# A change to a kernel

A Trainium2 kernel in raw Bass. Each change is traced through the code before it is run; then its result is given, and at the end why.

## The inputs

From the reference program:

~~~python
D_MODEL = 2048
BATCH = 1
SEQ = 256
DEPTH = 2
N_MIXERS = 3
EPS = 1e-6
SB_HEADS = 16
SB_HEAD_DIM = D_MODEL // SB_HEADS
SB_BLOCK = 128
GM_WIDTH = D_MODEL
GM_GROUPS = 16
GM_GROUP_DIM = GM_WIDTH // GM_GROUPS
GM_CHUNK = 128
RET_HEADS = 8
RET_QK_DIM = D_MODEL // RET_HEADS
RET_V_DIM = 2 * D_MODEL // RET_HEADS
RET_CHUNK = 128
ROPE_BASE = 10000.0
D_FF = -(-8 * D_MODEL // (3 * 256)) * 256
kernel_name = "hybrid_sb_gmlp_retention_trunk"
_drawn_inputs = setup_inputs
def setup_inputs(seed: int = 0) -> dict:
    key = jax.random.key(seed)
    ks = jax.random.split(key, 20)
    D, f32 = D_MODEL, jnp.float32
    n_sb = len(range(0, DEPTH, N_MIXERS))
    n_gm = len(range(1, DEPTH, N_MIXERS))
    n_ret = len(range(2, DEPTH, N_MIXERS))
    def w(k, shape, fan_in):
        return jax.random.normal(k, shape, f32) * (fan_in ** -0.5)
    def gain(k, shape):
        return 1.0 + 0.02 * jax.random.normal(k, shape, f32)
    return {
        "x": jax.random.normal(ks[0], (BATCH, SEQ, D), f32),
        "sb_norm": gain(ks[1], (n_sb, D)),
        "sb_w_qkv": w(ks[2], (n_sb, D, 3 * D), D),
        "sb_w_o": w(ks[3], (n_sb, D, D), D),
        "gm_norm": gain(ks[4], (n_gm, D)),
        "gm_w_in": w(ks[5], (n_gm, D, 2 * GM_WIDTH), D),
        "gm_v_norm": gain(ks[6], (n_gm, GM_WIDTH)),
        "gm_w_s": w(ks[7], (n_gm, GM_GROUPS, GM_CHUNK, GM_CHUNK), GM_CHUNK),
        "gm_b_s": 1.0 + 0.1 * jax.random.normal(ks[8], (n_gm, GM_GROUPS, GM_CHUNK), f32),
        "gm_w_o": w(ks[9], (n_gm, GM_WIDTH, D), GM_WIDTH),
        "ret_norm": gain(ks[10], (n_ret, D)),
        "ret_w_qkvg": w(ks[11], (n_ret, D, 6 * D), D),
        "ret_gn": gain(ks[12], (n_ret, 2 * D)),
        "ret_w_o": w(ks[13], (n_ret, 2 * D, D), 2 * D),
        "ffn_norm": gain(ks[14], (DEPTH, D)),
        "ffn_w_gate_up": w(ks[15], (DEPTH, D, 2 * D_FF), D),
        "ffn_w_down": w(ks[16], (DEPTH, D_FF, D), D_FF),
        "final_norm": gain(ks[17], (D,)),
    }
def setup_inputs(seed=0):
    import zlib
    import numpy as np
    out = dict(_drawn_inputs(seed))
    spreads = {}
    factors = {'sb_norm': 3.363,
     'gm_norm': 4.231,
     'gm_v_norm': 24.365,
     'ffn_norm': 3.083,
     'final_norm': 7.972,
     'gm_b_s': 2.741}
    for name, (base, spread) in spreads.items():
        noise = np.random.default_rng([zlib.crc32(name.encode()), seed]).standard_normal(out[name].shape)
        drawn = base * np.exp(spread * noise) if base else spread * noise
        out[name] = __import__('jax').numpy.asarray(drawn.astype(out[name].dtype))
    for name, factor in factors.items():
        out[name] = (out[name] * factor).astype(out[name].dtype)
    return out
~~~

## The kernel

This version passes the check below. Parts that the changes do not touch are left out, as marked.

~~~python
import concourse.bass as bass
from concourse import mybir
from contextlib import ExitStack
def hybrid_trunk(nc, x, sb_norm, sb_w_qkv, sb_w_o, gm_norm, gm_w_in, gm_v_norm, gm_w_s, gm_b_s, gm_w_o,
                 ffn_norm, ffn_w_gate_up, ffn_w_down, final_norm, out):
    f32 = mybir.dt.float32
    f32r = mybir.dt.float32r
    bf16 = mybir.dt.bfloat16
    ALU = mybir.AluOpType
    ACT = mybir.ActivationFunctionType
    AX = mybir.AxisListType
    P = 128
    Q = 32
    S, D = x.shape
    RT = S // P
    F = ffn_w_down.shape[1]
    CH = 512
    KD = D // P
    KF = F // P
    ND = D // CH
    NF = F // CH
    TC = CH // P
    A = (D - CH) // 2
    HEADS, DH = 16, D // 16
    HG = TC
    EPS = 1e-6
    SB_SCALE = float(DH) ** -0.5
    RING = 4
    LEAD = 3
    KP = 2
    PD = KD // KP
    PF = KF // KP
    assert PD % RING == 0 and 2 * PF % RING == 0
    AT_QKV = 0
    AT_SBO = AT_QKV + 3 * ND * PD
    AT_UP = [AT_SBO + ND * PD, 0]
    AT_DOWN = [AT_UP[0] + 2 * NF * PD, 0]
    AT_GMI = AT_DOWN[0] + ND * PF
    AT_GMO = AT_GMI + 2 * ND * PD
    AT_UP[1] = AT_GMO + ND * PD
    AT_DOWN[1] = AT_UP[1] + 2 * NF * PD
    PIECES = AT_DOWN[1] + ND * PF
    LATE = PD - TC // KP
    QK_FIRST = {15: (0, (0, 1)), 16: (0, (2, 3)), 17: (0, (4, 5)), 18: (0, (6, 7)), 19: (1, (0, 1)), 20: (1, (2,)),
                21: (1, (3, 4)), 22: (1, (5, 6)), 23: (1, (7,))}
    QK_ROUND = {PD * (1 + second) + 1 + n: (second, units) for second in range(2)
                for n, units in enumerate(((0, 1), (2,), (3,), (4,), (5,), (6,), (7,)))}
    PAIR = [(c, p) for ps in (range(LATE), range(LATE, PD)) for c in range(2) for p in ps]
    FIRST = PAIR + [(2, p) for p in range(PD)]
    SBO_PAIR = [(c, p) for c in range(2) for p in range(LATE)] + [(c, p) for p in range(LATE, PD) for c in range(2)]
    def half(v):
        return v % 2
    ctx = ExitStack()
    with ctx:
        def sb(name, shape, dt=f32):
            return ctx.enter_context(nc.sbuf_tensor(name, shape, dt))
        def sem(name):
            return ctx.enter_context(nc.semaphore(name))
        h = sb("h", [P, RT, D])
        xT = sb("xT", [P, KD, 2, S], f32r)
        xT_hi, xT_lo = xT[:, :, 0], xT[:, :, 1]
        raw = sb("raw", [P, RING, KP, CH])
        w_hi = sb("w_hi", [P, RING, KP, CH], f32r)
        w_lo = sb("w_lo", [P, RING, KP, CH], f32r)
# ... lines 65 to 85 left out
        HB = KF * S * 4
        def at(name, offset, shape, dt=f32):
            return nc.alloc_sbuf_tensor_at(name, shape, dt, offset=R0 + offset)
# ... lines 89 to 91 left out
        FREE = KD * S * 4
        CB = RT * CH * 4
# ... lines 94 to 98 left out
        ZW = 3 * P
        ZB = ZW * 4
# ... lines 101 to 113 left out
        acc = ctx.enter_context(nc.psum_tensor("acc", [P, 2 * RT * CH], f32))
        tp = [ctx.enter_context(nc.psum_tensor(f"tp{i}", [P, TC * S], f32)) for i in range(2)]
        raw_loaded = [sem(f"raw_loaded{i}") for i in range(RING)]
        hi_ready, lo_ready, used = sem("hi_ready"), sem("lo_ready"), sem("used")
# ... lines 118 to 120 left out
        x_loaded = [sem(f"x_loaded{c}") for c in range(ND)]
        x0_rest_loaded, w0_half_loaded = sem("x0_rest_loaded"), sem("w0_half_loaded")
        half_hi, half_lo, warm_filled = sem("half_hi"), sem("half_lo"), sem("warm_filled")
        n_turned = [sem(f"n{m}_turned") for m in range(4)]
        n_hi = [sem(f"n{m}_hi") for m in range(4)]
        n_lo = [sem(f"n{m}_lo") for m in range(4)]
# ... lines 127 to 150 left out
        rstd_r = [sem("rstd_r0"), sem("rstd_r1")]
        out_r0, out_act, out_dve, stored = sem("out_r0"), sem("out_act"), sem("out_dve"), sem("stored")
        block = ctx.enter_context(nc.Block())
        def fills(base, it, per, p):
            return base // RING + it * (per // RING) + p // RING + 1
        def acc_at(chunk, rt):
            return acc[:, bass.ds(half(chunk) * (RT * CH) + rt * CH, CH)]
        def acc_both(chunk):
            return acc[:, bass.ds(half(chunk) * (RT * CH), RT * CH)].rearrange("p (r n) -> p r n", r=RT)
        def tile(t, k):
            return t[:, bass.ds(k, 1), :].rearrange("p k t -> p (k t)")
        @block.sync
        def _(sp):
            def load_x(cs, done):
                sp.dma_start(h[:, :, cs], x[:, cs].rearrange("(r p) n -> p r n", p=P)).then_inc(done, 16)
            def load(base, it, per, p, src, k0):
                if not (base == 0 and isinstance(it, int) and it == 0 and p < RING):
                    sp.wait_ge(lo_ready, base + it * per + p - RING + 1)
                sp.dma_start(raw[:, p % RING], src[:, k0:k0 + KP, :]).then_inc(raw_loaded[p % RING], 16)
            qkv = sb_w_qkv[0].rearrange("(k p) n -> p k n", p=P)
            def first_round():
                for t, (sec, p) in enumerate(FIRST):
                    src = qkv[:, :, sec * D:sec * D + CH]
                    if t == 0:
                        sp.dma_start(raw[:, 0, 0:KP // 2], src[:, 0:KP // 2, :]).then_inc(w0_half_loaded, 16)
                        load_x(slice(0, CH // 2), x_loaded[0])
                        sp.dma_start(raw[:, 0, KP // 2:KP], src[:, KP // 2:KP, :]).then_inc(raw_loaded[0], 16)
                        load_x(slice(CH // 2, CH), x0_rest_loaded)
                        continue
                    if t in (2, 3, 5):
                        c = {2: 1, 3: 2, 5: 3}[t]
                        load_x(slice(c * CH, (c + 1) * CH), x_loaded[c])
                    load(AT_QKV, 0, 3 * PD, t, src, p * KP)
            def qkv_body(j):
                for sec in range(3):
                    src = qkv[:, :, bass.ds(j * CH + sec * D, CH)]
                    for p in range(PD):
                        load(AT_QKV, j, 3 * PD, sec * PD + p, src, p * KP)
            def square(base, w, first=0):
                src = w.rearrange("(k p) n -> p k n", p=P)
                with sp.Fori(first, w.shape[1] // CH) as c:
                    for p in range(PD):
                        load(base, c, PD, p, src[:, :, bass.ds(c * CH, CH)], p * KP)
# ... lines 194 to 232 left out
        def _(pool):
            for t, v in ((ident[:, :], 0.0), (below[:, :], 1.0), (upto[:, :], 1.0), (stop[:, :], 1.0),
                         (minus_half[:, :], -0.5), (left[:, ZW:ZW + 2], 1.0), (probT[:, :], 0.0)):
                nc.gpsimd.memset(t, v).then_inc(consts_filled, 1)
            pool.wait_ge(consts_filled, 7)
            def select(t, op, fill, base, pattern, mul):
                return nc.gpsimd.affine_select(out=t, in_=t, compare_op=op, fill=fill, base=base, pattern=pattern,
                                               channel_multiplier=mul)
            select(ident[:, :], ALU.not_equal, 1.0, 0, [[-1, P]], 1).then_inc(consts_ready, 1)
            select(below[:, :], ALU.is_gt, 0.0, 0, [[-1, P]], 1).then_inc(consts_ready, 1)
            select(upto[:, :], ALU.is_ge, 0.0, 0, [[1, P]], -1).then_inc(consts_ready, 1)
            select(stop[:, 0:P], ALU.is_ge, 0.0, 0, [[1, P]], -1).then_inc(consts_ready, 1)
            select(stop[:, P:3 * P], ALU.is_ge, 0.0, -P, [[1, 2 * P]], -1).then_inc(consts_ready, 1)
            for m, src in enumerate((ffn_norm[0], gm_norm[0], ffn_norm[1])):
                nc.gpsimd.dma_start(rows[m * KD:(m + 1) * KD, :],
                                    src.rearrange("(k p) -> k p", p=P)).then_inc(rows_loaded, 16)
            nc.gpsimd.dma_start(rows[3 * KD:4 * KD, :], gm_b_s[0]).then_inc(rows_loaded, 16)
            def power(m):
                pool.wait_ge(n_total[m], 1)
                nc.gpsimd.tensor_tensor(out=rstd[:, m, :], in0=total[:, m, :], in1=minus_half[:, :],
                                        op=ALU.pow).then_inc(n_rstd[m], 1)
            power(0)
            nc.gpsimd.dma_start(gain_bc[:, :], gm_v_norm[0:1, :].to_broadcast([P, D])).then_inc(vgain_loaded, 16)
            power(1)
            pool.wait_ge(used, AT_GMI)
            nc.gpsimd.dma_start(ws_raw[:, :, :], gm_w_s[0].rearrange("g t s -> t g s")).then_inc(ws_loaded, 16)
            power(2)
            power(5)
            pool.wait_ge(vn_ready, RT)
            nc.gpsimd.dma_start(gain_bc[:, :], final_norm[0:1, :].to_broadcast([P, D])).then_inc(fgain_loaded, 16)
            power(3)
            for r in range(RT):
                pool.wait_ge(total_r[r], 1)
                nc.gpsimd.tensor_tensor(out=rstd[:, 4, r:r + 1], in0=total[:, 4, r:r + 1],
                                        in1=minus_half[:, r:r + 1], op=ALU.pow).then_inc(rstd_r[r], 1)
        @block.scalar
        def _(act):
            act.dma_start(rows_first[:, :], sb_norm[0].rearrange("(k p) -> k p", p=P)).then_inc(first_loaded, 16)
            def split(base, it, per, p):
                act.wait_ge(raw_loaded[p % RING], 16 * fills(base, it, per, p))
                if not (base == 0 and isinstance(it, int) and it == 0 and p < RING):
                    act.wait_ge(used, base + it * per + p - RING + 1)
                nc.scalar.activation(w_hi[:, p % RING], raw[:, p % RING], ACT.Copy).then_inc(hi_ready, 1)
            def ahead(base, it, per, p):
                if not (base == AT_DOWN[1] and isinstance(it, int) and base + it * per + p + LEAD >= PIECES):
                    split(base, it, per, p + LEAD)
            def turned_gained(m, c, seen):
                act.wait_ge(n_turned[m], seen)
                for k in range(TC):
                    last = nc.scalar.activation(tile(xT_hi, c * TC + k),
                                                tp[0 if m or half(c) == 0 else 1][:, k * S:(k + 1) * S], ACT.Copy,
                                                scale=cols[:, bass.ds(c * TC + (m * KD + k), 1)])
                last.then_inc(n_hi[m], 1)
            def x_tiles_gained(ks, seen):
                act.wait_ge(n_turned[0], seen)
                for k in ks:
                    nc.scalar.activation(tile(xT_hi, k), tp[half(k // TC)][:, (k % TC) * S:(k % TC + 1) * S], ACT.Copy,
                                         scale=cols[:, k:k + 1]).then_inc(n_hi[0], 1)
            def split_half(p, n, done):
                ks = slice(n * KP // 2, (n + 1) * KP // 2)
                nc.scalar.activation(w_hi[:, p, ks], raw[:, p, ks], ACT.Copy).then_inc(done, 1)
            def squares(m, c, src):
                for r in range(RT):
                    last = nc.scalar.activation(junk[:, r], src[:, r], ACT.Square,
                                                accum_out=sumsq[:, m, r, bass.ds(c, 1)])
                last.then_inc(n_sq[m], 1)
            def carry(which, m, c):
                act.wait_ge(res_ready[which], c + 1)
                nc.scalar.activation(h[:, :, bass.ds(c * CH, CH)], res[:, :, :], ACT.Copy)
                squares(m, c, res)
            def norm_chunk(which, m, c):
                carry(which, m, c)
                turned_gained(m, c, c + 1)
            def q_or_k(j, sec, dst, done, t_end):
                act.wait_ge(used, AT_QKV + j * (3 * PD) + t_end)
                if not isinstance(j, int):
                    act.wait_ge(qk_turned, j * 2 - 1 + sec)
                for r in range(RT):
                    last = nc.scalar.activation(dst[:, r], acc_at(j * 3 + sec, r), ACT.Copy, scale=rstd[:, 0, r:r + 1])
                last.then_inc(done, 1)
            def qkT_copy(g, second):
                act.wait_ge(qk_turned, g * 2 + (1 + second))
                nc.scalar.activation((kT if second else qT)[:, :, :], (k_t if second else q_t)[:, :, :],
                                     ACT.Copy).then_inc(qkT_ready, 1)
            def v_scaled(j):
                act.wait_ge(used, AT_QKV + j * (3 * PD) + 3 * PD)
                for r in range(RT):
                    last = nc.scalar.activation(v_f[:, r], acc_at(j * 3 + 2, r), ACT.Copy, scale=rstd[:, 0, r:r + 1])
                last.then_inc(v_out, 1)
            def sigmoids(g, i):
                act.wait_ge(z_ready, g * HG + (i + 1))
                nc.scalar.activation(keep[:, :], tp[0][:, 0:ZW], ACT.Sigmoid, scale=-SB_SCALE)
                nc.scalar.activation(take[:, :], tp[0][:, 0:ZW], ACT.Sigmoid, scale=SB_SCALE).then_inc(sig_ready, 1)
            def probT_copy(g, i):
                act.wait_ge(pT_turned, i + 1)
                nc.scalar.activation(probT[:, :], tp[0][:, CH:CH + ZW], ACT.Copy).then_inc(pT_ready, 1)
            def probT_blocks(g, i, sources):
                if 0 in sources:
# ... lines 331 to 341 left out
            def o_high(g, i):
                act.wait_ge(o_ready, g * HG + (i + 1))
                nc.scalar.activation(tile(hid_hi, g * HG + i), tp[1][:, (i % 2) * CH:(i % 2) * CH + S],
                                     ACT.Copy).then_inc(o_hi, 1)
            def attention(g, t):
                if t == 1:
# ... lines 348 to 354 left out
                    if t == 9 + 4 * i:
                        o_high(g, i)
                    if t in (6 + 4 * i, 7 + 4 * i):
                        probT_blocks(g, i, ((0, 1), (2, 3))[t - 6 - 4 * i])
            act.wait_ge(w0_half_loaded, 16)
            split_half(0, 0, half_hi)
            act.wait_ge(rows_turned, 1)
            nc.scalar.activation(cols[:, 0:KD], tp[1][:, 0:KD], ACT.Copy).then_inc(cols_ready, 1)
            act.wait_ge(cols_ready, 1)
            x_tiles_gained((0, 1), 1)
            act.wait_ge(raw_loaded[0], 16)
            split_half(0, 1, hi_ready)
            x_tiles_gained((2, 3), 2)
            act.wait_ge(raw_loaded[1], 16)
            split_half(1, 0, half_hi)
            split_half(1, 1, hi_ready)
            x_tiles_gained((4, 5), 3)
            split(AT_QKV, 0, 3 * PD, 2)
            x_tiles_gained((6, 7), 3)
            def qkv_round(j, with_attention):
                for t in range(3 * PD):
                    if not with_attention and t == 1:
                        x_tiles_gained(range(2 * TC, 3 * TC), 4)
                    ahead(AT_QKV, j, 3 * PD, t)
                    if not with_attention:
                        if t == 8:
                            x_tiles_gained(range(3 * TC, 4 * TC), 5)
                        if 3 <= t < 3 + ND:
                            c = t - 3
                            if c:
                                act.wait_ge(n_sq[0], c)
                            if c == ND - 1:
                                act.wait_ge(x_loaded[c], 16)
                            squares(0, c, h[:, :, c * CH:(c + 1) * CH])
                        if t == 6:
                            act.wait_ge(rows_turned, 2)
                            nc.scalar.activation(cols[:, KD:5 * KD], tp[0][:, 0:4 * KD],
                                                 ACT.Copy).then_inc(cols_ready, 1)
                    if t == (PD - 1 if with_attention else PD + LATE - 1):
                        if not with_attention:
                            act.wait_ge(n_rstd[0], 1)
                        q_or_k(j, 0, q_s, q_out, t + 1)
                    if t == 2 * PD - 1:
                        q_or_k(j, 1, k_s, k_out, 2 * PD)
                    if t == 3 * PD - 1:
                        v_scaled(j)
                    if with_attention:
                        attention(j - 1, t)
# ... lines 403 to 406 left out
            for s in range(2 * PD):
# ... lines 408 to 419 left out
                if s == 2 * PD - 1:
                    norm_chunk(0, 1, 0)
            def residual_rest(which, m, base, first):
                with act.Fori(first, ND) as c:
                    for p in range(PD):
                        ahead(base, c, PD, p)
                        if p == 1:
                            carry(which, m, c - 1)
                        if p == 6:
                            turned_gained(m, c - 1, c)
            residual_rest(0, 1, AT_SBO, 2)
            def gate_silu(layer, i, pieces=PD):
                act.wait_ge(used, AT_UP[layer] + pieces + i * (2 * PD))
                for r in range(RT):
                    last = nc.scalar.activation(gate[:, r], acc_at(0, r), ACT.Silu,
                                                scale=rstd[:, 1 + 2 * layer, r:r + 1])
                last.then_inc(gate_ready[layer], 1)
            def hidden_high(layer, i):
                act.wait_ge(f_turned[layer], i + 1)
                nc.scalar.activation(hid_hi[:, bass.ds(i * TC, TC), :],
                                     tp[1][:, :].rearrange("p (k t) -> p k t", k=TC), ACT.Copy).then_inc(f_hi[layer], 1)
# ... lines 441 to 470 left out
            def gelu(c, dst, pieces=PD):
                act.wait_ge(used, AT_GMI + pieces + c * PD)
                for r in range(RT):
                    last = nc.scalar.activation(dst[r], acc_at(c, r), ACT.Gelu_apprx_tanh, scale=rstd[:, 2, r:r + 1])
                last.then_inc(gelu_ready, 1)
# ... lines 476 to 491 left out
            def y_high(c):
                act.wait_ge(y_turned, c + 1)
                nc.scalar.activation(hid_hi[:, bass.ds(c * TC, TC), :],
                                     tp[0][:, :].rearrange("p (k t) -> p k t", k=TC), ACT.Copy).then_inc(y_hi, 1)
            def u_chunk(c, carried):
                for p in range(PD):
                    ahead(AT_GMI + ND * PD, c, PD, p)
                    if p == 6 and carried:
                        y_high(c - 1)
                    if p == PD - 1:
                        gelu(c + ND, [u_s[:, r] for r in range(RT)])
# ... lines 503 to 511 left out
            def mean_squares(r, c):
                return nc.scalar.activation(junk[:, r], h[:, r, c * CH:(c + 1) * CH], ACT.Square, scale=float(D) ** -0.5,
                                            accum_out=sumsq[:, 4, r, c:c + 1])
            def final_squares(c):
                act.wait_ge(res_ready[3], c + 1)
                for r in range(RT):
                    last = mean_squares(r, c)
                last.then_inc(n_sq[4], 1)
# ... lines 520 to 531 left out
            act.wait_ge(rstd_r[1], 1)
            nc.scalar.activation(h[:, 1, A:D - CH], h[:, 1, A:D - CH], ACT.Copy, scale=rstd[:, 4, 1:2]).then_inc(out_act, 1)
            act.wait_ge(out_act, 1)
            act.dma_start(out.rearrange("(r p) n -> p r n", p=P)[:, 1, A:D - CH], h[:, 1, A:D - CH]).then_inc(stored, 16)
        @block.vector
        def _(dve):
            def split(base, it, per, p):
                dve.wait_ge(hi_ready, base + it * per + p + 1)
                nc.vector.tensor_tensor(w_lo[:, p % RING], raw[:, p % RING], w_hi[:, p % RING].bitcast(f32),
                                        ALU.subtract).then_inc(lo_ready, 1)
            def ahead(base, it, per, p):
                if not (base == AT_DOWN[1] and isinstance(it, int) and base + it * per + p + LEAD >= PIECES):
                    split(base, it, per, p + LEAD)
            def gained_low(m, c, seen):
                dve.wait_ge(n_hi[m], seen)
                for k in range(TC):
                    last = nc.vector.scalar_tensor_tensor(
                        out=tile(xT_lo, c * TC + k), in0=tp[0 if m or half(c) == 0 else 1][:, k * S:(k + 1) * S],
                        scalar=cols[:, bass.ds(c * TC + (m * KD + k), 1)], in1=tile(xT_hi, c * TC + k).bitcast(f32),
                        op0=ALU.mult, op1=ALU.subtract)
                last.then_inc(n_lo[m], 1)
            def x_tiles_low(ks):
                for k in ks:
                    dve.wait_ge(n_hi[0], k // 2 * 2 + 2)
                    nc.vector.scalar_tensor_tensor(
                        out=tile(xT_lo, k), in0=tp[half(k // TC)][:, (k % TC) * S:(k % TC + 1) * S],
                        scalar=cols[:, k:k + 1], in1=tile(xT_hi, k).bitcast(f32), op0=ALU.mult,
                        op1=ALU.subtract).then_inc(n_lo[0], 1)
            def split_half(p, n, ready, seen, done):
                ks = slice(n * KP // 2, (n + 1) * KP // 2)
                dve.wait_ge(ready, seen)
                nc.vector.tensor_tensor(w_lo[:, p, ks], raw[:, p, ks], w_hi[:, p, ks].bitcast(f32),
                                        ALU.subtract).then_inc(done, 1)
            def turn_res(p, ready, seen, done):
                units = ((0, 1), (2,), (3,), (4,), (5,), (6, 7))[p] if p < 6 else ()
                if p == 0:
                    dve.wait_ge(ready, seen)
                for n in units:
                    for b in (2 * (n % 2), 2 * (n % 2) + 1):
                        a = n // 2
                        last = nc.vector.transpose(
                            tp[0][b * Q:(b + 1) * Q, :].rearrange("p (k r q t) -> p k r q t", k=TC, r=RT, q=4)[:, :, :, a],
                            res[a * Q:(a + 1) * Q, :, :].rearrange("p r (k q c) -> p k r q c", k=TC, q=4)[:, :, :, b])
                if p == 5:
                    last.then_inc(done, 1)
            def mean_square(m, seen):
                dve.wait_ge(n_sq[m], seen)
                nc.vector.tensor_reduce(out=total[:, m, :], in_=sumsq[:, m], op=ALU.add, axis=AX.X).then_inc(n_step[m], 1)
                dve.wait_ge(n_step[m], 1)
                nc.vector.tensor_scalar(total[:, m, :], total[:, m, :], 1.0 / D, EPS, ALU.mult,
                                        ALU.add).then_inc(n_total[m], 1)
            def add_residual(which, chunk, seen, dst):
                dve.wait_ge(used, seen)
                nc.vector.tensor_tensor(dst, acc_both(chunk), h[:, :, bass.ds(chunk * CH, CH)],
                                        ALU.add).then_inc(res_ready[which], 1)
            def turn_x(c, units):
                if 0 in units:
                    dve.wait_ge(x_loaded[c], 16)
                    dve.wait_ge(n_lo[0], TC * (c - 1))
                for n in units:
                    for b in (2 * (n % 2), 2 * (n % 2) + 1):
                        a = n // 2
                        last = nc.vector.transpose(
                            tp[c % 2][b * Q:(b + 1) * Q, :].rearrange("p (k r q t) -> p k r q t", k=TC, r=RT,
                                                                       q=4)[:, :, :, a],
                            h[a * Q:(a + 1) * Q, :, c * CH:(c + 1) * CH].rearrange("p r (k q c) -> p k r q c", k=TC,
                                                                                   q=4)[:, :, :, b])
                if 7 in units:
                    last.then_inc(n_turned[0], 1)
# ... lines 601 to 624 left out
            def turn_blocks(g, i):
                dve.wait_ge(prob_ready, g * HG + (i + 1))
                if i:
                    dve.wait_ge(pT_ready, g * HG + i)
                nc.vector.transpose(prob_blk[:, :], prob[:, :]).then_inc(blocks_turned, 1)
            def o_low(g, i):
                dve.wait_ge(o_hi, g * HG + (i + 1))
                nc.vector.tensor_tensor(tile(hid_lo, g * HG + i), tp[1][:, (i % 2) * CH:(i % 2) * CH + S],
                                        tile(hid_hi, g * HG + i).bitcast(f32), ALU.subtract).then_inc(o_lo, 1)
            def attention(g, t):
                for i in range(HG):
                    if t == 5 + 4 * i:
                        break_stick(g, i)
                        turn_blocks(g, i)
                for i in range(HG):
                    if t == 9 + 4 * i:
                        o_low(g, i)
            nc.vector.memset(junk[:, :, :], 0.0).then_inc(warm_filled, 1)
            split_half(0, 0, half_hi, 1, half_lo)
            dve.wait_ge(cols_ready, 1)
            x_tiles_low((0, 1))
            split_half(0, 1, hi_ready, 1, lo_ready)
            x_tiles_low((2, 3))
            split_half(1, 0, half_hi, 2, half_lo)
            split_half(1, 1, hi_ready, 2, lo_ready)
            x_tiles_low((4, 5))
            split(AT_QKV, 0, 3 * PD, 2)
            x_tiles_low((6, 7))
            dve.wait_ge(consts_ready, 5)
            def qkv_round(j, with_attention):
                for t in range(3 * PD):
                    if t == 1 and not with_attention:
                        x_tiles_low(range(2 * TC, 3 * TC))
                    ahead(AT_QKV, j, 3 * PD, t)
                    if not with_attention:
                        if 2 <= t < 8:
                            turn_x(3, ((0, 1), (2,), (3,), (4,), (5,), (6, 7))[t - 2])
                        if t == 7:
                            mean_square(0, ND)
                        if t == 9:
                            x_tiles_low(range(3 * TC, 4 * TC))
                    if with_attention:
                        attention(j - 1, t)
                    qk = QK_ROUND if with_attention else QK_FIRST
                    if t in qk:
                        turn_qk(j, *qk[t])
# ... lines 671 to 674 left out
            for s in range(2 * PD):
# ... lines 676 to 684 left out
                if s == 2 * PD - 1:
                    gained_low(1, 0, 1)
                    dve.wait_ge(n_sq[1], 1)
                    add_residual(0, 1, AT_SBO + 2 * PD, res[:, :, :])
            def residual_rest(which, m, base, first):
                with dve.Fori(first, ND) as c:
                    for p in range(PD):
                        ahead(base, c, PD, p)
                        turn_res(p, res_ready[which], c, n_turned[m])
                        if p == 7:
                            gained_low(m, c - 1, c)
                        if p == PD - 1:
                            dve.wait_ge(n_sq[m], c)
                            add_residual(which, c, base + PD + c * PD, res[:, :, :])
            residual_rest(0, 1, AT_SBO, 2)
            def up_out(layer, i):
                dve.wait_ge(used, AT_UP[layer] + 2 * PD + i * (2 * PD))
                dve.wait_ge(gate_ready[layer], i + 1)
                for r in range(RT):
                    last = nc.vector.scalar_tensor_tensor(
                        out=res[:, r], in0=acc_at(1, r), scalar=rstd[:, 1 + 2 * layer, r:r + 1], in1=gate[:, r],
                        op0=ALU.mult, op1=ALU.mult)
                last.then_inc(f_res[layer], 1)
            def turn_hidden(layer, i, n):
                if n == 0:
                    dve.wait_ge(f_res[layer], i + 1)
                for b in (2 * (n % 2), 2 * (n % 2) + 1):
                    a = n // 2
                    last = nc.vector.transpose(
                        tp[1][b * Q:(b + 1) * Q, :].rearrange("p (k r q t) -> p k r q t", k=TC, r=RT, q=4)[:, :, :, a],
                        res[a * Q:(a + 1) * Q, :, :].rearrange("p r (k q c) -> p k r q c", k=TC, q=4)[:, :, :, b])
                if n == 7:
                    last.then_inc(f_turned[layer], 1)
            def hidden_low(layer, i):
                dve.wait_ge(f_hi[layer], i + 1)
                ks = bass.ds(i * TC, TC)
                nc.vector.tensor_tensor(hid_lo[:, ks, :], tp[1][:, :].rearrange("p (k t) -> p k t", k=TC),
                                        hid_hi[:, ks, :].bitcast(f32), ALU.subtract).then_inc(f_lo[layer], 1)
# ... lines 723 to 760 left out
            def v_stats(c):
                dve.wait_ge(gelu_ready, c + 1)
                for r in range(RT):
                    last = nc.vector.bn_stats(tile(stats[:, r], c), vn[:, r, bass.ds(c * CH, CH)])
                last.then_inc(stats_ready, 1)
# ... lines 766 to 776 left out
            def turn_ws(n):
                a, b = n // 4, n % 4
                last = nc.vector.transpose(wsT[b * Q:(b + 1) * Q, :, a * Q:(a + 1) * Q],
                                           ws_raw[a * Q:(a + 1) * Q, :, b * Q:(b + 1) * Q])
                if n == 15:
                    last.then_inc(wsT_ready, 1)
# ... lines 783 to 789 left out
            def norm_v(r):
                dve.wait_ge(n_rstd[5], 1)
                nc.vector.tensor_scalar(vn[:, r], vn[:, r], moments[:, r, 0:1], rstd[:, 5, r:r + 1], ALU.subtract,
                                        ALU.mult).then_inc(vn_step, 1)
                dve.wait_ge(vn_step, r + 1)
                nc.vector.tensor_tensor(vn[:, r], vn[:, r], gain_bc[:, :], ALU.mult).then_inc(vn_ready, 1)
            def ws_mask(c):
                for g in range(TC):
                    last = nc.vector.tensor_tensor(ws_cur[:, g], tile(wsT, c * TC + g), upto[:, :], ALU.mult)
                last.then_inc(ws_cur_ready, 1)
            def gated(c):
                dve.wait_ge(mixed_ready, c + 1)
                dve.wait_ge(gelu_ready, c + (ND + 1))
                for r in range(RT):
                    for g in range(TC):
                        cs = slice(g * P, (g + 1) * P)
                        last = nc.vector.scalar_tensor_tensor(
                            out=res[:, r, cs], in0=tp[1][:, r * CH + g * P:r * CH + (g + 1) * P],
                            scalar=cols[:, bass.ds(c * TC + (4 * KD + g), 1)], in1=u_s[:, r, cs],
                            op0=ALU.add, op1=ALU.mult)
                last.then_inc(y_ready, 1)
            def y_low(c):
                dve.wait_ge(y_hi, c + 1)
                ks = bass.ds(c * TC, TC)
                nc.vector.tensor_tensor(hid_lo[:, ks, :], tp[0][:, :].rearrange("p (k t) -> p k t", k=TC),
                                        hid_hi[:, ks, :].bitcast(f32), ALU.subtract).then_inc(y_lo, 1)
# ... lines 816 to 851 left out
            def part_mean_square():
                nc.vector.tensor_reduce(out=total[:, 4, :], in_=sumsq[:, 4, :, 0:ND - 1], op=ALU.add,
                                        axis=AX.X).then_inc(part_step, 1)
                dve.wait_ge(part_step, 1)
                nc.vector.tensor_scalar(total[:, 4, :], total[:, 4, :], EPS, None, ALU.add).then_inc(part_ready, 1)
            def gain_final(c):
                dve.wait_ge(n_sq[4], c + 1)
                for r in range(RT):
                    last = nc.vector.tensor_tensor(h[:, r, c * CH:(c + 1) * CH], h[:, r, c * CH:(c + 1) * CH],
                                                   gain_bc[:, c * CH:(c + 1) * CH], ALU.mult)
                last.then_inc(gained, 1)
# ... lines 863 to 877 left out
            def last_add(r):
                nc.vector.tensor_tensor(h[:, r, last_cs], acc_at(ND - 1, r), h[:, r, last_cs],
                                        ALU.add).then_inc(res_ready[3], 1)
                dve.wait_ge(res_ready[3], ND + r)
                nc.vector.tensor_tensor(res[:, r], h[:, r, last_cs], gain_bc[:, last_cs],
                                        ALU.mult).then_inc(last_gained, 1)
            def last_rstd(r):
                dve.wait_ge(n_sq[4], ND + r)
                nc.vector.tensor_tensor(total[:, 4, r:r + 1], sumsq[:, 4, r, ND - 1:ND], total[:, 4, r:r + 1],
                                        ALU.add).then_inc(total_r[r], 1)
                dve.wait_ge(rstd_r[r], 1)
            def scaled(dst, src, r):
                return nc.vector.tensor_scalar(dst, src, rstd[:, 4, r:r + 1], None, ALU.mult)
            dve.wait_ge(part_ready, 1)
# ... lines 892 to 897 left out
            scaled(h[:, 0, last_cs], res[:, 0], 0).then_inc(out_r0, 1)
            dve.wait_ge(used, PIECES)
            last_add(1)
            last_rstd(1)
            scaled(h[:, 1, 0:A // 3], h[:, 1, 0:A // 3], 1).then_inc(out_dve, 1)
            scaled(h[:, 1, A // 3:A], h[:, 1, A // 3:A], 1).then_inc(out_dve, 1)
            dve.wait_ge(last_gained, 2)
            scaled(h[:, 1, last_cs], res[:, 1], 1).then_inc(out_dve, 1)
        @block.tensor
        def _(pe):
            def piece(base, it, per, p, chunk, k0, K, hi, lo, first=False):
                if first and p < 2:
                    pe.wait_ge(half_lo, p + 1)
                elif first:
                    pe.wait_ge(lo_ready, base + it * per + p + 1)
                else:
                    pe.wait_ge(hi_ready, base + it * per + p + 1)
                    for k in range(KP):
                        kt = k0 + k
                        for r in range(RT):
                            rs = slice(r * P, (r + 1) * P)
                            for part in (hi, lo):
                                nc.tensor.matmul(acc_at(chunk, r), part[:, kt, rs], w_hi[:, p % RING, k],
                                                 start=(kt == 0 and part is hi), stop=False)
                    pe.wait_ge(lo_ready, base + it * per + p + 1)
                    for k in range(KP):
                        kt = k0 + k
                        for r in range(RT):
                            last = nc.tensor.matmul(acc_at(chunk, r), hi[:, kt, r * P:(r + 1) * P],
                                                    w_lo[:, p % RING, k], start=False, stop=(kt == K - 1))
                    last.then_inc(used, 1)
                    return
                for k in range(KP):
                    kt = k0 + k
                    if first:
                        if p == 0 and k == KP // 2:
                            turn_x0(1, x0_rest_loaded)
                        if p < 2 and k == KP // 2:
                            pe.wait_ge(lo_ready, p + 1)
                        pe.wait_ge(n_lo[0], kt + 1)
                    for r in range(RT):
                        rs = slice(r * P, (r + 1) * P)
                        dst = acc_at(chunk, r)
                        nc.tensor.matmul(dst, hi[:, kt, rs], w_hi[:, p % RING, k], start=(kt == 0), stop=False)
                        nc.tensor.matmul(dst, hi[:, kt, rs], w_lo[:, p % RING, k], start=False, stop=False)
                        last = nc.tensor.matmul(dst, lo[:, kt, rs], w_hi[:, p % RING, k], start=False,
                                                stop=(kt == K - 1))
                last.then_inc(used, 1)
            def turn(dst, src):
                for k in range(TC):
                    for r in range(RT):
                        last = nc.tensor.transpose(dst[:, k * S + r * P:k * S + (r + 1) * P],
                                                   src[:, r, k * P:(k + 1) * P], ident[:, :])
                return last
            def turn_rows(dst, src, n):
                nc.tensor.transpose(dst, src[:, :], ident[0:n, 0:n]).then_inc(rows_turned, 1)
            def turn_x(c):
                pe.wait_ge(x_loaded[c], 16)
                if c == 1:
                    pe.wait_ge(cols_ready, 1)
                if c >= 2:
                    pe.wait_ge(n_lo[0], TC * (c - 1))
                turn(tp[c % 2], h[:, :, c * CH:(c + 1) * CH]).then_inc(n_turned[0], 1)
            def turn_x0(u, loaded):
                pe.wait_ge(loaded, 16)
                for k in (2 * u, 2 * u + 1):
                    for r in range(RT):
                        last = nc.tensor.transpose(tp[0][:, k * S + r * P:k * S + (r + 1) * P],
                                                   h[:, r, k * P:(k + 1) * P], ident[:, :])
                last.then_inc(n_turned[0], 1)
            def warm_up(n):
                pe.wait_ge(warm_filled, 1)
                for _ in range(n):
                    nc.tensor.matmul(acc[:, 0:CH], junk[:, 0, 0:P], junk[:, 0, :], start=True, stop=True)
            def scores(g, i):
                if i == 0:
                    pe.wait_ge(qkT_ready, g * 2 + 2)
                    pe.wait_ge(v_out, g + 1)
                else:
                    pe.wait_ge(sig_ready, g * HG + i)
                for r in range(RT):
                    keys = (r + 1) * P
                    dst = tp[0][:, r * P:r * P + keys]
                    rs = slice(r * P, (r + 1) * P)
                    last = nc.tensor.matmul(dst, qT[:, i, rs], kT[:, i, 0:keys], start=True, stop=True)
                last.then_inc(z_ready, 1)
            def turn_prob(g, i):
                pe.wait_ge(prob_ready, g * HG + (i + 1))
                if i:
                    pe.wait_ge(pT_ready, g * HG + i)
                for b in range(3):
                    last = nc.tensor.transpose(tp[0][:, CH + b * P:CH + (b + 1) * P], prob[:, b * P:(b + 1) * P],
                                               ident[:, :])
                last.then_inc(pT_turned, 1)
            def values(g, i):
                pe.wait_ge(pT_ready, g * HG + (i + 1))
                if i >= 2:
                    pe.wait_ge(o_lo, g * HG + (i - 1))
                o = tp[1][:, (i % 2) * CH:(i % 2) * CH + S]
                hs = slice(i * P, (i + 1) * P)
                for n, (dst, cs) in enumerate(((o, slice(0, 2 * P)), (o[:, P:2 * P], slice(2 * P, 3 * P)))):
                    last = nc.tensor.matmul(dst, v_f[:, n, hs], probT[:, cs], start=(n == 0), stop=(n == 1))
                last.then_inc(o_ready, 1)
            def attention(g, t):
                for i in range(HG):
                    if t == 5 + 4 * i:
                        scores(g, i)
                for i in range(HG):
                    if t == 9 + 4 * i:
                        values(g, i)
            def first_round():
                for t, (sec, p) in enumerate(FIRST):
                    if sec == 2 and p == 0:
                        pe.wait_ge(q_out, 1)
                    piece(AT_QKV, 0, 3 * PD, t, sec, p * KP, KD, xT_hi, xT_lo, first=sec == 0)
                    if t < 2:
                        turn_x(1 + t)
                    if t == 5:
                        pe.wait_ge(rows_loaded, 4 * 16)
                        turn_rows(tp[0][:, 0:4 * KD], rows, 4 * KD)
            def qkv_round(j):
                for sec in range(3):
                    for p in range(PD):
                        t = sec * PD + p
                        if p == 0:
                            pe.wait_ge((k_out, v_out, q_out)[sec], j + (1 if sec == 2 else 0))
                        piece(AT_QKV, j, 3 * PD, t, j * 3 + sec, p * KP, KD, xT_hi, xT_lo)
                        attention(j - 1, t)
            warm_up(7)
            pe.wait_ge(consts_ready, 1)
            pe.wait_ge(first_loaded, 16)
            turn_rows(tp[1][:, 0:KD], rows_first, KD)
            turn_x0(0, x_loaded[0])
            warm_up(4)
            first_round()
            with pe.Fori(1, ND) as j:
                qkv_round(j)
            g = ND - 1
            pe.wait_ge(k_out, ND)
            for s, (c, p) in enumerate(SBO_PAIR):
                if p * KP >= (ND - 1) * TC and c == 0:
                    pe.wait_ge(o_lo, p * KP + KP)
                elif s == 0:
# ... lines 1041 to 1052 left out
            pe.wait_ge(res_ready[0], 1)
            turn(tp[0], res).then_inc(n_turned[1], 1)
            def residual_rest(which, base, hi, lo, first):
                with pe.Fori(first, ND) as c:
                    for p in range(PD):
                        piece(base, c, PD, p, c, p * KP, KD, hi, lo)
                    pe.wait_ge(res_ready[which], c)
            residual_rest(0, AT_SBO, hid_hi, hid_lo, 2)
            def ffn_up(layer, which):
                m = 1 + 2 * layer
                for t, (sec, p) in enumerate(PAIR):
                    if sec == 0 and p * KP % TC == 0:
                        pe.wait_ge(n_lo[m], p * KP // TC + 1)
                    if sec == 1 and p == 0:
                        pe.wait_ge(res_ready[which], ND)
# ... lines 1068 to 1125 left out
            ROWWISE = 2 * PF - RING
# ... lines 1127 to 1155 left out
_INS = ["x", "sb_norm", "sb_w_qkv", "sb_w_o", "gm_norm", "gm_w_in", "gm_v_norm", "gm_w_s", "gm_b_s", "gm_w_o",
        "ffn_norm", "ffn_w_gate_up", "ffn_w_down", "final_norm"]
def kernel(**inputs):
# ... lines 1159 to 1164 left out
    for name in _INS:
# ... lines 1166 to 1171 left out
        args.append(nc.dram_tensor(f"in_{name}", a.shape, _mybir.dt.from_np(a.dtype), kind="ExternalInput").ap())
    rows, width = arrays["in_x"].shape
    out = nc.dram_tensor("out_0", (rows, width), _mybir.dt.float32, kind="ExternalOutput").ap()
# ... lines 1175 to 1178 left out
~~~

## The check

Each version is built for the chip and then run in the instruction-level simulator with its race detector on. The run must end, and the outputs must be finite and agree with the reference within bounds. A version can fail by a data race, a semaphore race, a deadlock, NaN or inf, wrong values, a read of memory that it has not written, or a refusal by the build. The simulator fills memory that was never written with NaN and refuses most reads of bytes that still belong to an earlier tile.

## Change 1, to the kernel above

~~~diff
--- before.py
+++ after.py
@@ -157,6 +157,10 @@
             return acc[:, bass.ds(half(chunk) * (RT * CH) + rt * CH, CH)]
         def acc_both(chunk):
             return acc[:, bass.ds(half(chunk) * (RT * CH), RT * CH)].rearrange("p (r n) -> p r n", r=RT)
+        def x_turned(k):
+            if k < TC and k % 2 == 1:
+                return acc[:, (RT + k // 2) * CH:(RT + k // 2) * CH + S]
+            return tp[half(k // TC)][:, k % TC * S:(k % TC + 1) * S]
         def tile(t, k):
             return t[:, bass.ds(k, 1), :].rearrange("p k t -> p (k t)")
         @block.sync
@@ -286,7 +290,7 @@
             def x_tiles_gained(ks, seen):
                 act.wait_ge(n_turned[0], seen)
                 for k in ks:
-                    nc.scalar.activation(tile(xT_hi, k), tp[half(k // TC)][:, (k % TC) * S:(k % TC + 1) * S], ACT.Copy,
+                    nc.scalar.activation(tile(xT_hi, k), x_turned(k), ACT.Copy,
                                          scale=cols[:, k:k + 1]).then_inc(n_hi[0], 1)
             def split_half(p, n, done):
                 ks = slice(n * KP // 2, (n + 1) * KP // 2)
@@ -361,13 +365,15 @@
             act.wait_ge(rows_turned, 1)
             nc.scalar.activation(cols[:, 0:KD], tp[1][:, 0:KD], ACT.Copy).then_inc(cols_ready, 1)
             act.wait_ge(cols_ready, 1)
-            x_tiles_gained((0, 1), 1)
+            x_tiles_gained((0,), 1)
+            x_tiles_gained((1,), 1)
             act.wait_ge(raw_loaded[0], 16)
             split_half(0, 1, hi_ready)
-            x_tiles_gained((2, 3), 2)
             act.wait_ge(raw_loaded[1], 16)
             split_half(1, 0, half_hi)
+            x_tiles_gained((2,), 2)
             split_half(1, 1, hi_ready)
+            x_tiles_gained((3,), 2)
             x_tiles_gained((4, 5), 3)
             split(AT_QKV, 0, 3 * PD, 2)
             x_tiles_gained((6, 7), 3)
@@ -552,9 +558,9 @@
                 last.then_inc(n_lo[m], 1)
             def x_tiles_low(ks):
                 for k in ks:
-                    dve.wait_ge(n_hi[0], k // 2 * 2 + 2)
+                    dve.wait_ge(n_hi[0], k + 1 if k < TC else k // 2 * 2 + 2)
                     nc.vector.scalar_tensor_tensor(
-                        out=tile(xT_lo, k), in0=tp[half(k // TC)][:, (k % TC) * S:(k % TC + 1) * S],
+                        out=tile(xT_lo, k), in0=x_turned(k),
                         scalar=cols[:, k:k + 1], in1=tile(xT_hi, k).bitcast(f32), op0=ALU.mult,
                         op1=ALU.subtract).then_inc(n_lo[0], 1)
             def split_half(p, n, ready, seen, done):
@@ -644,9 +650,10 @@
             dve.wait_ge(cols_ready, 1)
             x_tiles_low((0, 1))
             split_half(0, 1, hi_ready, 1, lo_ready)
-            x_tiles_low((2, 3))
             split_half(1, 0, half_hi, 2, half_lo)
+            x_tiles_low((2,))
             split_half(1, 1, hi_ready, 2, lo_ready)
+            x_tiles_low((3,))
             x_tiles_low((4, 5))
             split(AT_QKV, 0, 3 * PD, 2)
             x_tiles_low((6, 7))
@@ -906,42 +913,22 @@
         @block.tensor
         def _(pe):
             def piece(base, it, per, p, chunk, k0, K, hi, lo, first=False):
-                if first and p < 2:
-                    pe.wait_ge(half_lo, p + 1)
-                elif first:
-                    pe.wait_ge(lo_ready, base + it * per + p + 1)
-                else:
-                    pe.wait_ge(hi_ready, base + it * per + p + 1)
-                    for k in range(KP):
-                        kt = k0 + k
-                        for r in range(RT):
-                            rs = slice(r * P, (r + 1) * P)
-                            for part in (hi, lo):
-                                nc.tensor.matmul(acc_at(chunk, r), part[:, kt, rs], w_hi[:, p % RING, k],
-                                                 start=(kt == 0 and part is hi), stop=False)
-                    pe.wait_ge(lo_ready, base + it * per + p + 1)
-                    for k in range(KP):
-                        kt = k0 + k
-                        for r in range(RT):
-                            last = nc.tensor.matmul(acc_at(chunk, r), hi[:, kt, r * P:(r + 1) * P],
-                                                    w_lo[:, p % RING, k], start=False, stop=(kt == K - 1))
-                    last.then_inc(used, 1)
-                    return
+                pe.wait_ge(hi_ready, base + it * per + p + 1)
                 for k in range(KP):
                     kt = k0 + k
                     if first:
-                        if p == 0 and k == KP // 2:
-                            turn_x0(1, x0_rest_loaded)
-                        if p < 2 and k == KP // 2:
-                            pe.wait_ge(lo_ready, p + 1)
                         pe.wait_ge(n_lo[0], kt + 1)
                     for r in range(RT):
                         rs = slice(r * P, (r + 1) * P)
-                        dst = acc_at(chunk, r)
-                        nc.tensor.matmul(dst, hi[:, kt, rs], w_hi[:, p % RING, k], start=(kt == 0), stop=False)
-                        nc.tensor.matmul(dst, hi[:, kt, rs], w_lo[:, p % RING, k], start=False, stop=False)
-                        last = nc.tensor.matmul(dst, lo[:, kt, rs], w_hi[:, p % RING, k], start=False,
-                                                stop=(kt == K - 1))
+                        for part in (hi, lo):
+                            nc.tensor.matmul(acc_at(chunk, r), part[:, kt, rs], w_hi[:, p % RING, k],
+                                             start=(kt == 0 and part is hi), stop=False)
+                pe.wait_ge(lo_ready, base + it * per + p + 1)
+                for k in range(KP):
+                    kt = k0 + k
+                    for r in range(RT):
+                        last = nc.tensor.matmul(acc_at(chunk, r), hi[:, kt, r * P:(r + 1) * P],
+                                                w_lo[:, p % RING, k], start=False, stop=(kt == K - 1))
                 last.then_inc(used, 1)
             def turn(dst, src):
                 for k in range(TC):
@@ -958,17 +945,42 @@
                 if c >= 2:
                     pe.wait_ge(n_lo[0], TC * (c - 1))
                 turn(tp[c % 2], h[:, :, c * CH:(c + 1) * CH]).then_inc(n_turned[0], 1)
-            def turn_x0(u, loaded):
+            def turn_x0(ks, loaded):
                 pe.wait_ge(loaded, 16)
-                for k in (2 * u, 2 * u + 1):
+                for k in ks:
                     for r in range(RT):
-                        last = nc.tensor.transpose(tp[0][:, k * S + r * P:k * S + (r + 1) * P],
+                        last = nc.tensor.transpose(x_turned(k)[:, r * P:(r + 1) * P],
                                                    h[:, r, k * P:(k + 1) * P], ident[:, :])
                 last.then_inc(n_turned[0], 1)
             def warm_up(n):
                 pe.wait_ge(warm_filled, 1)
                 for _ in range(n):
                     nc.tensor.matmul(acc[:, 0:CH], junk[:, 0, 0:P], junk[:, 0, :], start=True, stop=True)
+            def early_products(p, k, part, weight):
+                kt = p * KP + k
+                for r in range(RT):
+                    last = nc.tensor.matmul(acc_at(0, r), part[:, kt, r * P:(r + 1) * P], weight[:, p, k],
+                                            start=(kt == 0 and part is xT_hi and weight is w_hi), stop=False)
+                return last
+            def early_piece(p):
+                pe.wait_ge(half_hi, p + 1)
+                pe.wait_ge(n_hi[0], p * KP + 1)
+                early_products(p, 0, xT_hi, w_hi)
+                if p == 0:
+                    turn_x0((2, 3), x0_rest_loaded)
+                if p == 1:
+                    turn_x(1)
+                pe.wait_ge(half_lo, p + 1)
+                early_products(p, 0, xT_hi, w_lo)
+                pe.wait_ge(n_lo[0], p * KP + 1)
+                early_products(p, 0, xT_lo, w_hi)
+                pe.wait_ge(hi_ready, p + 1)
+                pe.wait_ge(n_hi[0], p * KP + 2)
+                early_products(p, 1, xT_hi, w_hi)
+                pe.wait_ge(lo_ready, p + 1)
+                early_products(p, 1, xT_hi, w_lo)
+                pe.wait_ge(n_lo[0], p * KP + 2)
+                early_products(p, 1, xT_lo, w_hi).then_inc(used, 1)
             def scores(g, i):
                 if i == 0:
                     pe.wait_ge(qkT_ready, g * 2 + 2)
@@ -1009,9 +1021,12 @@
                 for t, (sec, p) in enumerate(FIRST):
                     if sec == 2 and p == 0:
                         pe.wait_ge(q_out, 1)
-                    piece(AT_QKV, 0, 3 * PD, t, sec, p * KP, KD, xT_hi, xT_lo, first=sec == 0)
                     if t < 2:
-                        turn_x(1 + t)
+                        early_piece(t)
+                    else:
+                        piece(AT_QKV, 0, 3 * PD, t, sec, p * KP, KD, xT_hi, xT_lo, first=sec == 0)
+                    if t == 1:
+                        turn_x(2)
                     if t == 5:
                         pe.wait_ge(rows_loaded, 4 * 16)
                         turn_rows(tp[0][:, 0:4 * KD], rows, 4 * KD)
@@ -1027,8 +1042,8 @@
             pe.wait_ge(consts_ready, 1)
             pe.wait_ge(first_loaded, 16)
             turn_rows(tp[1][:, 0:KD], rows_first, KD)
-            turn_x0(0, x_loaded[0])
-            warm_up(4)
+            turn_x0((0, 1), x_loaded[0])
+            warm_up(2)
             first_round()
             with pe.Fori(1, ND) as j:
                 qkv_round(j)
~~~

### Trace

1. The diff, hunk by hunk.
- New `x_turned(k)`: k=1 and k=3 map to `acc` columns (2+k//2)*512, 256 wide. Every other k keeps its old `tp` slice.
- ACT `x_tiles_gained` reads `x_turned(k)`. The start order becomes k=0, k=1, split(0,1), split(1,0), k=2, split(1,1), k=3.
- DVE `x_tiles_low` reads `x_turned(k)` and waits `n_hi[0]` at k+1 for k<4. The order is changed to match.
- PE `piece`: the `first` arm is merged into the hi-then-lo form. The waits on `half_lo` and the inner `turn_x0` leave it.
- `turn_x0(ks, loaded)` writes `x_turned(k)`. New `early_products` and `early_piece` serve p=0,1.
- `first_round` calls `early_piece` for t<2, with `turn_x(2)` after t=1. `turn_x(1)` moves inside `early_piece(1)`. The second warm-up goes from 4 to 2.

2. Constants: RT=2, CH=512, TC=4, KP=2, PD=8, KD=16, S=256, RING=4, LATE=8-2=6. `acc` is 2048 fp32, four banks; `acc_at(0,r)` is banks 0 and 1, and `acc_at(1,r)` is banks 2 and 3. Each `tp` has two banks. So k=0 sits in tp0 bank 0, k=1 in acc bank 2, k=2 in tp0 bank 1, k=3 in acc bank 3. Columns 1024..1279 and 1536..1791 are inside `acc`, and each fits one bank. `k % TC * S` parses as (k%TC)*S. Slicing an AP again is the form that `o[:, P:2*P]` already uses.

3. Could a chunk-1 product overwrite k=1 or k=3 before it is read? FIRST is (0,0..5), (1,0..5), (0,6),(0,7), (1,6),(1,7), (2,0..7), so banks 2 and 3 are first written by products at t=6. Before that, piece t=5 (kt=10,11) waited `pe.wait_ge(n_lo[0], kt + 1)`, which is 12. n_lo at 4 already means DVE finished k=0..3, and DVE itself waited n_hi 4, so ACT has also finished. At t=6 kt=0 carries start=True and clears the written-bits of both banks.

4. Bank conflicts in the start phase. `turn_x0((0, 1))` writes tp0.0 and acc.2 before n_turned=1. The warm-ups write acc.0. `turn_x0((2, 3))` writes tp0.1 and acc.3 while ACT and DVE may be reading only tp0.0 and acc.2. Early products write acc.0 and acc.1, where nothing reads yet.
ACT against DVE: DVE takes k after n_hi>=k+1 while ACT may be on k+1. The pairs are tp0.0/acc.2, acc.2/tp0.1, tp0.1/acc.3 and acc.3/tp1.0; each has two different banks. For k=4,5 both sit in tp1.0, and DVE waits for 4//2*2+2=6, so ACT is done with both and moves to tp1.1. The Trainium skill's rule on PSUM collisions by bank × quadrant is met.

5. Can the new order deadlock? ACT: split(0,0) gives half_hi=1; cols; n_turned>=1, k=0 gives n_hi=1; k=1 gives 2; split(0,1) gives hi_ready=1; split(1,0) gives half_hi=2; n_turned>=2, k=2 gives 3; split(1,1) gives hi_ready=2; k=3 gives 4; n_turned>=3, k=4,5 give 6; split 2; k=6,7 give 8.
DVE: half_lo=1; n_lo=1,2; lo_ready=1; half_lo=2 (half_hi 2); n_lo=3 (n_hi 3); lo_ready=2; n_lo=4; then k=4,5.
PE: `turn_x0` gives n_turned=1; half_hi 1, n_hi 1, product; `turn_x0((2, 3), x0_rest_loaded)` gives n_turned=2; half_lo 1, n_lo 1, hi_ready 1, n_hi 2, lo_ready 1, n_lo 2, used=1.
Piece 1: half_hi 2 and n_hi 3 need only n_turned=2, which is present. `turn_x(1)` gives n_turned=3, then half_lo 2, n_lo 3, hi_ready 2, n_hi 4, lo_ready 2, n_lo 4, used=2. `turn_x(2)` waits n_lo 4 and gives n_turned=4. Every wait is fed by an earlier link.

6. Does SP feed this? It issues w0 half, x first half, the w0 rest, x rest, raw[1], then x chunk 1 at t=2, raw[2], chunk 2 at t=3 and raw[3], all without a semaphore wait. Only t=4 waits lo_ready>=1, which step 5 reaches. x_loaded[1], needed inside `early_piece(1)`, is therefore never behind PE.

7. Every operand of the early products against its writer:
- xT_hi[kt], w_hi[p,0]: n_hi p*2+1 and half_hi p+1.
- xT_hi, w_lo[p,0]: half_lo p+1.
- xT_lo[p*2]: n_lo p*2+1.
- w_hi[p,1]: hi_ready p+1; xT_hi[p*2+1]: n_hi p*2+2.
- w_lo[p,1]: lo_ready p+1; xT_lo[p*2+1]: n_lo p*2+2.
`split_half` n=0 covers slot index 0 and n=1 covers index 1. All six products of each piece are covered for both r.

8. Accumulation: is start set exactly once per bank? `start=(kt == 0 and part is xT_hi and weight is w_hi)` compares the very objects passed in. It is true for p=0, k=0, once for r=0 (bank 0) and once for r=1 (bank 1). The transposes between products touch tp0.1, acc.3 and tp1, so their clearing does not reach banks 0 and 1. Later products have kt>0 or another operand, so they add. Pieces from t=2 use kt>=4 in section 0, with no second start; kt=15 carries the stop at t=13.

9. Waits lost from the old `first` arm of `piece`: lo_ready before the w_hi products becomes hi_ready there, with lo_ready before the w_lo products. n_lo kt+1 still precedes both hi and lo parts. The non-first path keeps its order. `used` rises once per piece on the last matmul; the Trainium skill states that matmuls start and complete in program order, so slot reuse by ACT at `used` stays covered. Raw slot 0 is refilled on lo_ready 1, set by DVE after both of its halves, which follow both ACT halves.

10. Overwrites of `tp`. `turn_x(1)` writes tp1 after cols_ready 1, so the cols copy out of tp1 is finished. `turn_x(2)` writes tp0 after n_lo 4. The rows turn at t=5 follows n_lo 12. DVE's own `turn_x(3)` keeps n_lo 8.

11. Semaphores: n_hi[0] is raised only by ACT and half_hi only by ACT. n_turned[0] is raised by PE up to 4, and DVE's fifth follows its k=8..11 work, whose n_hi values need n_turned 4. No wait here has two candidate increments. The new PE waits on n_hi and half_hi add readers only.

12. Operand legality: the fp32 transposes of `h` by `ident` go to fp32 PSUM; ACT and DVE read one PSUM operand each, as before. The parts of `attention`, `ffn_up` and the others left out do not decide this, since the changes do not touch them.

13. Forecast. The riskiest access is the borrowed acc banks 2 and 3, closed by `pe.wait_ge(n_lo[0], kt + 1)` in pieces 2 to 5 ahead of t=6. The next riskiest is ACT and DVE sharing a bank at n_hi k+1, closed by the bank alternation of step 4. No fault was found, so a pass is expected.

Verdict before the run: it passes the check (chance of passing: 92 in 100).

### Result

The version passed the check. It also gave the right result on a Trainium2 chip.

## Why change 1 passed

A near version failed with a data race:

~~~text
PsumBankConflict: PSUM bank conflict (core 0): DVE READ(tp0) and the earlier Activation READ(tp0) both use PSUM bank 4, partitions 0-31, and nothing orders them: the earlier instruction is Activation instruction #5 and engine DVE is only synchronized with Activation instructions through #4.
Prior Instruction I-1804 : ACT Activation wait:S[n0_turned]>=1 out=[dt.float32r@xT_set+512:[[8192, 128], [1, 256]]] in=[dt.float32@tp0_set+256:[[1024, 128], [1, 256]], 0, dt.float32@cols_set+1:[[80, 128], [1, 1]], 0] func=ActivationFunctionType.Copy  update:S[n0_hi]++1
[cut]
~~~

From that version to this one:

~~~diff
--- before.py
+++ after.py
@@ -158,4 +158,8 @@
         def acc_both(chunk):
             return acc[:, bass.ds(half(chunk) * (RT * CH), RT * CH)].rearrange("p (r n) -> p r n", r=RT)
+        def x_turned(k):
+            if k < TC and k % 2 == 1:
+                return acc[:, (RT + k // 2) * CH:(RT + k // 2) * CH + S]
+            return tp[half(k // TC)][:, k % TC * S:(k % TC + 1) * S]
         def tile(t, k):
             return t[:, bass.ds(k, 1), :].rearrange("p k t -> p (k t)")
@@ -287,5 +291,5 @@
                 act.wait_ge(n_turned[0], seen)
                 for k in ks:
-                    nc.scalar.activation(tile(xT_hi, k), tp[half(k // TC)][:, (k % TC) * S:(k % TC + 1) * S], ACT.Copy,
+                    nc.scalar.activation(tile(xT_hi, k), x_turned(k), ACT.Copy,
                                          scale=cols[:, k:k + 1]).then_inc(n_hi[0], 1)
             def split_half(p, n, done):
@@ -557,5 +561,5 @@
                     dve.wait_ge(n_hi[0], k + 1 if k < TC else k // 2 * 2 + 2)
                     nc.vector.scalar_tensor_tensor(
-                        out=tile(xT_lo, k), in0=tp[half(k // TC)][:, (k % TC) * S:(k % TC + 1) * S],
+                        out=tile(xT_lo, k), in0=x_turned(k),
                         scalar=cols[:, k:k + 1], in1=tile(xT_hi, k).bitcast(f32), op0=ALU.mult,
                         op1=ALU.subtract).then_inc(n_lo[0], 1)
@@ -946,5 +950,5 @@
                 for k in ks:
                     for r in range(RT):
-                        last = nc.tensor.transpose(tp[0][:, k * S + r * P:k * S + (r + 1) * P],
+                        last = nc.tensor.transpose(x_turned(k)[:, r * P:(r + 1) * P],
                                                    h[:, r, k * P:(k + 1) * P], ident[:, :])
                 last.then_inc(n_turned[0], 1)
~~~

The riskiest place is the weakened DVE wait, `k + 1 if k < TC else k // 2 * 2 + 2`. DVE may now read tile k=0 while ACT reads k=1. The PSUM skill page says any two engines on one bank and quadrant collide, reads against reads included. The starting kernel waited for both tiles of a pair.

What keeps it right is `if k < TC and k % 2 == 1:` with `return acc[:, (RT + k // 2) * CH:(RT + k // 2) * CH + S]`. Tiles 0 to 3 then lie in tp0's first bank, `acc`'s third bank, tp0's second and `acc`'s fourth. From k=4 the pair wait stands.

The near version has the same wait but reads `tp[half(k // TC)][:, (k % TC) * S:(k % TC + 1) * S]`. Its message names ACT reading `tp0_set+256` into `xT_set+512`, which is k=1. The DVE read in bank 4 is likely k=0. DVE was synchronized only through Activation #4, and the conflicting read was #5. All four hunks together move that tile: PE writes it, and ACT and DVE read it, through `x_turned`.

The borrowed banks are free again in time: pieces before t=6 wait on `n_lo[0]` up to 12, and chunk 1 starts there at t=6.

The trace in hindsight. The forecast was right. Step 4 decided it, naming the bank alternation that the near version lacks; step 3 closed the reuse of the borrowed banks. No step's conclusion is false here. Step 8's list of transposes between products is short: `turn_x(2)` after t=1 and the rows turn at t=5 also write tp0's first bank, but neither reaches `acc`. Step 4 lists only ACT one tile ahead of DVE. ACT may be further ahead: up to three within tiles 0 to 3, whose four banks are distinct, and on tiles 4 to 7 in tp1 while DVE is still on tile 2 or 3. Recounted: `n_turned[0]` reaches 4 from PE, t=5 waits for `n_lo` 12, the stop for kt=15 falls at t=13, and SP first waits at t=4 for `lo_ready` 1. The simulator pass agrees with steps 5 and 8 on deadlock and accumulation; the correct chip run is reported separately. No deciding step rests on left-out lines.

To carry over. When a wait between two engines reading PSUM is loosened from a pair of tiles to one, check that every tile the first engine may have reached beyond those the wait covers lies in a different bank or quadrant from the one the second reads. If tiles move to borrowed accumulator banks, also find the wait that ends those reads before the banks' first product.
